# A change to a kernel

A Trainium2 kernel in raw Bass. Each change is traced through the code before it is run; then its result is given, and at the end why.

## The inputs

From the reference program:

~~~python
D_MODEL = 1024
BATCH = 1
SEQ = 256
DEPTH = 1
PLE_DIM = 256
EPS = 1e-6
RET_HEADS = 4
RET_DK = 128
RET_DV = 128
RET_CHUNK = 128
SWA_HEADS = 8
SWA_KV_HEADS = 2
SWA_GROUP = SWA_HEADS // SWA_KV_HEADS
SWA_HD = 64
WINDOW = 128
N_GROUPS = 4
EXPERTS_PER_GROUP = 8
N_EXPERTS = N_GROUPS * EXPERTS_PER_GROUP
EXPERT_FF = 256
TOP_K = 2
RET_QK = RET_HEADS * RET_DK
RET_V = RET_HEADS * RET_DV
SWA_Q = SWA_HEADS * SWA_HD
SWA_KV = SWA_KV_HEADS * SWA_HD
IN_SPLITS = (RET_QK, RET_QK, RET_V, RET_V, SWA_Q, SWA_KV, SWA_KV, D_MODEL, D_MODEL)
IN_WIDTH = sum(IN_SPLITS)
DEPTH_2 = 2
CTX_LEN = 256
GRID_W = 64
N_BRANCHES = 3
NA_HEADS = 8
NA_HEAD_DIM = 64
NA_WIDTH = NA_HEADS * NA_HEAD_DIM
NA_WIN_H = 8
NA_WIN_W = 16
GM_GROUPS = 4
GM_CHUNK = 128
GM_GROUP_DIM = 128
GM_WIDTH = GM_GROUPS * GM_GROUP_DIM
MLA_HEADS = 8
MLA_Q_RANK = 256
MLA_KV_RANK = 128
MLA_NOPE = 64
MLA_ROPE = 32
MLA_V = 64
MLA_QK = MLA_NOPE + MLA_ROPE
ROPE_AXIS_PAIRS = MLA_ROPE // 4
ROPE_THETA = 10000.0
def setup_inputs(seed=0):
    out = dict(first_inputs(seed))
    for name, value in second_inputs(seed + 1).items():
        if name != "x":
            out[name + "_2"] = value
    return out
def setup_inputs(seed=0):
    import zlib
    import numpy as np
    out = dict(_drawn_inputs(seed))
    spreads = {}
    factors = {'ret_gn_g': 3.67,
     'q_norm_g': 4.237,
     'k_norm_g': 4.325,
     'b_router_group': 3.081,
     'b_router_expert': 2.678,
     'ple_gate_norm_g': 8.0,
     'ple_norm_g': 6.32,
     'ctx_2': 3.168,
     'g_norm1_2': 8.0,
     'g_norm2_2': 5.313,
     'na_q_gain_2': 8.0,
     'na_k_gain_2': 8.0,
     'na_rpb_2': 43.308,
     'gm_ln_g_2': 8.0,
     'gm_ln_b_2': 8.0,
     'gm_b_s_2': 8.0,
     'mla_cq_gain_2': 8.0,
     'mla_ckv_gain_2': 8.0,
     'mla_w_uq_2': 2.936,
     'mla_q_gain_2': 8.0,
     'mla_k_gain_2': 8.0,
     'attn_sinks': 8.0}
    for name, (base, spread) in spreads.items():
        noise = np.random.default_rng([zlib.crc32(name.encode()), seed]).standard_normal(out[name].shape)
        drawn = base * np.exp(spread * noise) if base else spread * noise
        out[name] = jnp.asarray(drawn.astype(out[name].dtype))
    for name, factor in factors.items():
        out[name] = (out[name] * factor).astype(out[name].dtype)
    return out
~~~

## The kernel

This version passes the check below. Parts that the changes do not touch are left out, as marked.

~~~python
from contextlib import ExitStack
import numpy as np
import concourse.bass as bass
from concourse import mybir
F32 = mybir.dt.float32
F32R = mybir.dt.float32r
ALU = mybir.AluOpType
ACT = mybir.ActivationFunctionType
AX = mybir.AxisListType
P = 128
D = 1024
KD = D // P
S = 256
ST = S // P
# ... lines 15 to 24 left out
MLA_H, MLA_QK, MLA_NOPE, MLA_ROPE, MLA_V = 8, 96, 64, 32, 64
# ... lines 26 to 40 left out
LC_G, LC_B, LC_WS, LC_BS, N_LC = 0, 512, 1024, 1536, 2048
RING = 3
# ... lines 43 to 46 left out
GROUPS_F = 4
# ... lines 48 to 53 left out
MT = MOD_COLS // P
MOD_TILES = 6 * KD
class Plan:
# ... lines 57 to 83 left out
    def chunk(self, block, k0, kn, c0, cn, end, tile):
# ... lines 85 to 193 left out
    plan.tile("n_ffn", "act")
# ... lines 195 to 203 left out
        L = f"B{l}"
# ... lines 205 to 246 left out
def program(nc, t, out):
    plan = make_plan(t)
    ctx = ExitStack()
    with ctx:
# ... lines 251 to 257 left out
        def sem(name):
            return ctx.enter_context(nc.semaphore(name))
        X = sb("X", [P, KD, 2 * S])
        HH = sb("HH", [P, KD, 2 * S], F32R)
        HL = sb("HL", [P, KD, 2 * S], F32R)
# ... lines 263 to 268 left out
        TMP = sb("TMP", [P, 2, 512])
        CST = sb("CST", [P, 3, P])
        VEC = sb("VEC", [P, N_VEC])
        LC = sb("LC", [P, N_LC])
# ... lines 273 to 275 left out
        SM = sb("SM", [P, 320])
# ... lines 277 to 279 left out
        IDENT, ONES, BLK = CST[:, 0, :], CST[:, 1, :], CST[:, 2, :]
# ... lines 281 to 293 left out
        NS = cut(4096, KD, 512)
        NS2 = cut(0, KD, 512)
# ... lines 296 to 308 left out
        MR = SM[:, 224:224 + 2 * MT]
# ... lines 310 to 312 left out
        BMOD = VEC[:, VEC_AT["bmod"][0]:VEC_AT["bmod"][0] + 96]
        PL = cut(0, KD, S)
        PLSQ = cut(2048, KD, S)
        loaded_in = sem("loaded_in")
        landed = [sem(f"weights_landed{i}") for i in range(RING)]
# ... lines 318 to 323 stand in the diff
        act_step, dve_step = sem("act_step"), sem("dve_step")
        squares, rstd, scaled, normed = sem("squares"), sem("rstd"), sem("scaled"), sem("normed")
        silu_c, modded, evac = sem("silu_c"), sem("modded"), sem("evacuated")
        masked = sem("ret_masked")
        ret_done = sem("retention_done")
# ... lines 329 to 335 left out
        merged, merged_hi, merged_split = sem("merged"), sem("merged_high"), sem("merged_split")
# ... lines 337 to 347 left out
        hid_hi, hid_ready, x_ready, gv_ready = sem("hid_high"), sem("hid_ready"), sem("x_ready"), sem("gv_ready")
# ... lines 349 to 357 left out
        def lens(l):
            T = 2 * S if l == 0 else S
            return dict(
# ... lines 361 to 363 left out
                MK=BR[:, :].rearrange("p (h n) -> p h n", h=MLA_H),
# ... lines 365 to 379 left out
        def chunk_views(i):
            b, k0, kn, c0, cn = plan.chunks[i]
            _, _, kt, cols = plan.blocks[b]
            src = ring[:, b % RING, 0:kt * cols].rearrange("p (k n) -> p k n", k=kt)[:, k0:k0 + kn, c0:c0 + cn]
# ... lines 384 to 427 left out
        def dense_units(q, k, v, y, T, bias):
            units = []
            for qt in range(T // P):
                k0, nk = (0, 512) if qt < ST else (S, S)
# ... lines 432 to 467 left out
        def _(sp):
            for dst, src in ((X[:, :, 0:S], t["xT"].rearrange("(k p) n -> p k n", p=P)),
                             (VEC[:, :], t["vec"]), (CST[:, :, :], t["cst"])):
                sp.dma_start(dst, src).then_inc(loaded_x, 16)
            def wait_used(n):
                kind, count = plan.block_end[plan.blocks[n][0]]
                sp.wait_ge(tile_ready if kind == "tile" else lo_done, count)
            def load_block(n, fresh=False):
                name, src, kt, cols = plan.blocks[n]
                if n >= RING and not fresh:
                    wait_used(n - RING)
                sp.dma_start(ring[:, n % RING, 0:kt * cols].rearrange("p (k n) -> p k n", k=kt),
                             src.rearrange("(k p) n -> p k n", p=P)).then_inc(landed[n % RING], 16)
            for n in range(RING):
                load_block(n)
            for dst, src in ((BR[:, 0:3584], t["mask1"]), (SM[0:1, 256:256 + 36], t["b_r"]),
# ... lines 484 to 487 left out
                sp.dma_start(dst, src).then_inc(loaded_in, 16)
# ... lines 489 to 550 left out
            for k in range(0, KD, 2):
                sp.wait_ge(x_ready, X_UPDATES - KD + k + 2)
                sp.dma_start(out[k * P:k * P + 2 * P].rearrange("(k p) n -> p k n", p=P), X[:, k:k + 2, 0:S]
# ... lines 554 to 556 left out
        def _(gp):
            gp.wait_ge(tile_ready, plan.tile_at["B0out7"] + 1)
# ... lines 559 to 561 left out
                if n >= 2:
                    gp.wait_ge(mod2_used, n - 1)
                gp.dma_start(MW2[:, n % 2, :], t["w_mod2"][n]).then_inc(mw2_landed[n % 2], 16)
            gp.wait_ge(mod2_used, MOD_TILES)
            gp.dma_start(BR[:, :], t["na_bias"][1]).then_inc(bias1_loaded, 16)
# ... lines 567 to 573 stand in the diff
                ph[0] += 1
                pe.drain().then_inc(phase["pe"], 1)
                for e in ("act", "dve"):
                    pe.wait_ge(phase[e], ph[0])
            def open_tile(name):
                n = plan.tile_at[name]
                if n >= ACC:
                    reader, count = plan.freed[plan.tiles[n - ACC][0]]
                    pe.wait_ge(freed[reader], count)
                return PS[:, n % ACC, :]
            def weights(name):
                n = plan.block_at[name]
                _, _, kt, cols = plan.blocks[n]
                pe.wait_ge(landed[n % RING], 16 * (n // RING + 1))
                return ring[:, n % RING, 0:kt * cols].rearrange("p (k n) -> p k n", k=kt)
            def fm(W, tile, c0, M, rhs, kt, T):
                bank = open_tile(tile)
                for k in range(kt):
                    mm = pe.matmul(bank[0:M, 0:T], W[:, k, c0:c0 + M], rhs(k), start=(k == 0), stop=(k == kt - 1))
                mm.then_inc(tile_ready, 1)
            def split_weights():
                i = c["chunk"]
                c["chunk"] += 1
# ... lines 597 to 603 left out
            def fm3(tile, T, x=None):
                bank = open_tile(tile)
# ... lines 606 to 611 left out
                mm.then_inc(tile_ready, 1)
            def fm3_first(tiles, T):
                banks = [open_tile(tile) for tile in tiles]
                W = [split_weights() for _ in tiles]
                for k in range(KD):
                    pe.wait_ge(normed, waits.pop(0))
                    for bank, w in zip(banks, W):
                        mm = product(bank[:, 0:T], [part[:, k, :] for part in w], (HH[:, k, 0:T], HL[:, k, 0:T]),
                                     k, k == 0, k == KD - 1)
                        if k == KD - 1:
                            mm.then_inc(tile_ready, 1)
            def tm3(name, n, cols):
                banks = [open_tile(f"{name}{j}") for j in range(n)]
                for q in range(4):
                    W = split_weights()
                    for j in range(n):
# ... lines 628 to 632 left out
                        if q == 3:
                            mm.then_inc(tile_ready, 1)
                    if q < 3:
                        mm.then_inc(part_used, 1)
            def tm3_small(name, n, cols, bias=None):
                W = split_weights()
                for j in range(n):
                    at = slice(j * P, j * P + P)
                    bank = open_tile(f"{name}{j}")
                    for k in range(KD):
                        if waits:
                            pe.wait_ge(normed, waits.pop(0))
                        mm = product(bank[:, 0:cols], (HH[:, k, at], HL[:, k, at]), [w[:, k, :] for w in W], k,
                                     k == 0, k == KD - 1 and bias is None)
                    if bias is not None:
                        mm = pe.matmul(bank[:, 0:cols], ONES[0:1, :], bias, start=False, stop=True)
                    mm.then_inc(tile_ready, 1)
            def norm_sums(tile, n, sq, T, lhs=None):
                bank = open_tile(tile)
                for k in range(n):
                    c["squares"] += 1
# ... lines 654 to 659 stand in the diff
                    waits.append(c["normed"])
            def ns(T, where=NS):
                return lambda k: where[:, k, 0:T]
            def head_sums(tiles):
                for name in tiles:
                    bank = open_tile(name)
                    pe.wait_ge(hn_sq, c["hn"] + 1)
                    pe.matmul(bank[:, :], BLK, SQ[:, c["hn"] % 2, :], start=True, stop=True).then_inc(tile_ready, 1)
                    c["hn"] += 1
            def attention(units):
                u0 = c["unit"]
                c["unit"] += len(units)
# ... lines 672 to 708 left out
            def merge(L, n, T):
                for b in range(n):
                    yh, yl = branch_parts(b, T)
                    for hf in range(2):
                        for j in range(4):
                            fm3(f"{L}gate{b}{hf}{j}", T)
                        for j in range(4):
# ... lines 716 to 719 left out
                            for k in range(4):
                                if hf == 0 and j == 0:
                                    c["branch"] += 1
                                    pe.wait_ge(branch_split, c["branch"])
                                mm = product(bank[:, 0:T], [w[:, k, at] for w in W], (yh[:, k, :], yl[:, k, :]), k,
                                             k == 0, k == 3)
                            mm.then_inc(tile_ready, 1)
            def project_out(L, T):
                for j in range(KD):
                    if j == 0:
                        for k in range(KD):
                            c["merged"] += 1
                            out_waits.append(c["merged"])
                    fm3(f"{L}out{j}", T, lambda k: merged_parts(k, T))
            pe.wait_ge(loaded_x, 48)
            norm_sums("n_mix", KD, ns(S), S)
            h_ready(1)
            fm3_first([f"sq{j}" for j in range(FIRST)], S)
            for j in range(FIRST, 4):
                fm3(f"sq{j}", S)
# ... lines 740 to 753 left out
            def ret_scores(hd):
                bank = open_tile(f"ret_s{hd}")
                pe.matmul(bank[:, 0:S], RK[:, hd, 0:P], RQ[:, hd, :], start=True, stop=True)
                pe.matmul(bank[:, S:S + P], RK[:, hd, P:S], RQ[:, hd, P:S], start=True, stop=True
                          ).then_inc(tile_ready, 1)
            ret_scores(0)
            for hd in range(RET_H):
                if hd + 1 < RET_H:
                    ret_scores(hd + 1)
                bank = open_tile(f"ret_y{hd}")
                pe.wait_ge(masked, hd + 1)
                pe.matmul(bank[:, 0:S], RV[:, 0, hd * P:hd * P + P], RSM[:, hd % 2, 0:S], start=True, stop=False)
                pe.matmul(bank[:, P:S], RV[:, 1, hd * P:hd * P + P], RSM[:, hd % 2, S:S + P], start=False, stop=True
                          ).then_inc(tile_ready, 1)
            pe.wait_ge(evac, 1)
            yr = YR.rearrange("p h n -> p (h n)")
            for j in range(2):
                pe.matmul(open_tile(f"ret_mean{j}"), ONES, yr[:, j * 512:j * 512 + 512], start=True, stop=True
                          ).then_inc(tile_ready, 1)
            for j in range(2):
                bank = open_tile(f"ret_var{j}")
                pe.wait_ge(varsq, j + 1)
                pe.matmul(bank, ONES, SQ[:, j, :], start=True, stop=True).then_inc(tile_ready, 1)
            next_phase()
            attention(swa_units())
# ... lines 779 to 785 stand in the diff
            def gate_up(x, q0, q_mod):
                for q in range(4):
                    pe.wait_ge(moe_lo, q0 + q + 1 if isinstance(q0, int) else q0(q + 1))
                    W = moe_chunk(q_mod + q, q)[1:]
                    bank = PS[:, GU_BANKS[x.j][q // 2], (q % 2) * S:(q % 2) * S + S]
# ... lines 791 to 823 left out
                fm(W, f"ple{j}", j * P, P, lambda k: PIN[:, k, :], 2, S)
            norm_sums("n_pleg", KD, ns(S), S)
            h_ready(1)
            fm3_first(["pleg0", "pleg1"], S)
            for j in range(1, KD):
# ... lines 829 to 840 stand in the diff
                    behind = norms_behind(l, name) if name in ("q", "cq", "u") else {}
                    for j in range(n):
                        fm3(f"{L}{name}{j}", T)
                        for norm_tile, _ in behind.get(j, []):
                            _, sq, lhs, _, _ = items[int(norm_tile[6:])]
                            bank = open_tile(norm_tile)
                            for k, x in enumerate(sq):
                                c["hn"] += 1
                                pe.wait_ge(hn_sq, c["hn"])
                                mm = pe.matmul(bank[:, 0:x.shape[-1]], lhs, x, start=(k == 0),
                                               stop=(k == len(sq) - 1))
                            mm.then_inc(tile_ready, 1)
# ... lines 853 to 863 left out
                for q in range(T // P):
                    bank = open_tile(f"{L}mix{q}")
                    for g in range(GM_G):
                        pe.matmul(bank[:, g * P:g * P + P], b["GV"][:, q, g * P:g * P + P],
                                  LC[:, LC_WS + g * P:LC_WS + g * P + P], start=True, stop=False)
                        mm = pe.matmul(bank[:, g * P:g * P + P], ONES[0:1, :],
                                       LC[0:1, LC_BS + g * P:LC_BS + g * P + P], start=False, stop=True)
                    mm.then_inc(tile_ready, 1)
# ... lines 872 to 876 left out
                def raw(i):
                    bank, hd = open_tile(f"{L}raw{i}"), i % MLA_H
# ... lines 879 to 886 left out
                    mm.then_inc(tile_ready, 1)
                raw(0)
                for i in range(2 * MLA_H):
# ... lines 890 to 892 left out
                    bank = open_tile(f"{L}ss{i}")
                    pe.wait_ge(ml_sq, c["ml"] + i + 1)
                    pe.matmul(bank[0:MLA_QK, 0:Ti], ONES[0:MLA_QK, 0:MLA_QK], SQ[0:MLA_QK, i % 2, 0:Ti], start=True,
                              stop=True).then_inc(tile_ready, 1)
                    bank = open_tile(f"{L}rx{i}")
                    pe.wait_ge(freed["dve"], plan.freed[f"{L}raw{i}"][1])
                    src = b["MQ"][0:MLA_QK, i, 0:S] if i < MLA_H else b["MK"][0:MLA_QK, i - MLA_H, 0:S]
                    pe.matmul(bank[0:MLA_QK, 0:S], ROT, src, start=True, stop=True).then_inc(tile_ready, 1)
                c["ml"] += 2 * MLA_H
                for j in range(4):
                    bank = open_tile(f"{L}mv{j}")
                    pe.matmul(bank, b["CKV"][:, 0, j * P:j * P + P],
                              Wk[:, 0, MLA_H * MLA_QK:MLA_H * MLA_QK + 512], start=True, stop=True
                              ).then_inc(tile_ready, 1)
                next_phase()
                attention(mla_units(l))
# ... lines 909 to 915 stand in the diff
                        fm3_first([f"{L}up{j}" for j in range(FIRST)], T)
                    for j in range(0 if g else FIRST, GT):
                        fm3(f"{L}up{g * GT + j}", T)
                def down_group(g):
                    pe.wait_ge(hid_ready, FFN // P * l + GT * g + GT)
                    for j in range(KD):
                        fm3(f"{L}down{g}_{j}", T, lambda k: hidden(g, k, T))
                for g in range(GROUPS_F):
# ... lines 924 to 926 left out
                down_group(GROUPS_F - 1)
            next_phase()
        @block.scalar
        def _(act):
            ph = [0]
            c = dict(step=0, squares=0, rstd=0, hn=0, hnr=0, ml=0, unit=0, gate=0, x=0, chunk=0, scaled=0, merged=0)
# ... lines 933 to 937 left out
            def step(ins):
                c["step"] += 1
                ins.then_inc(act_step, 1)
                act.wait_ge(act_step, c["step"])
            def split(name):
                while c["chunk"] < plan.split_by[plan.tile_at[name]]:
                    i = c["chunk"]
                    c["chunk"] += 1
                    b = plan.chunks[i][0]
                    act.wait_ge(landed[b % RING], 16 * (b // RING + 1))
                    if i >= BUFS:
                        kind, count = plan.chunk_end[i - BUFS]
                        act.wait_ge(tile_ready if kind == "tile" else part_used, count)
                    src, hi, _ = chunk_views(i)
                    act.activation(hi, src, ACT.Copy).then_inc(hi_done, 1)
            def bank(name):
                split(name)
                act.wait_ge(tile_ready, plan.tile_at[name] + 1)
                return bank_of(name)
            def inverse_root(name, r, inv, T, M=P):
                act.activation(r, bank(name)[0:M, 0:T], ACT.Ln, bias=VEC[0:M, 0:1], scale=inv
                               ).then_inc(freed["act"], 1)
                act.wait_ge(freed["act"], plan.freed[name][1])
                return act.activation(r, r, ACT.Exp, scale=-0.5)
            def ln_exp():
                act.preload_act_table_set("natural_log_exp_and_others")
            def norm(tile, n, src, sq, T, inv, x_tiles=None, r=0):
                ln_exp()
                for k in range(n):
                    if x_tiles:
                        split(x_tiles(k))
                        c["x"] += 1
                        act.wait_ge(x_ready, c["x"])
                    act.activation(sq(k), src(k), ACT.Square).then_inc(squares, 1)
                inverse_root(tile, R[:, r, 0:T], inv, T).then_inc(rstd, 1)
            def norm_high(T, shift=None, where=NS):
                for k in range(KD):
                    for st in range(T // S):
                        at = slice(st * S, st * S + S)
                        c["scaled"] += 1
                        act.wait_ge(scaled, c["scaled"])
                        if shift is None:
                            act.activation(HH[:, k, at], where[:, k, at], ACT.Copy).then_inc(norm_hi, 1)
                        else:
                            act.activation(HH[:, k, at], where[:, k, at], ACT.Identity, bias=shift(st, k)
# ... lines 983 to 985 left out
            def attention(units):
                u0 = c["unit"]
                c["unit"] += len(units)
# ... lines 989 to 1020 left out
            def merge(L, ys, Y, T):
                n = len(ys)
                def merged_high(k):
                    c["merged"] += 1
                    act.wait_ge(merged, c["merged"])
                    act.activation(merged_parts(k, T)[0], Y[:, k, 0:T], ACT.Copy).then_inc(merged_hi, 1)
# ... lines 1027 to 1055 left out
            for j in range(4):
                if j < 3:
                    act.activation(SQ[:, j % 2, :], qk[:, j * 512:j * 512 + 512], ACT.Square).then_inc(hn_sq, 1)
# ... lines 1059 to 1074 left out
            act.drain().then_inc(evac, 1)
            yr = YR.rearrange("p h n -> p (h n)")
            for j in range(2):
                act.wait_ge(centred, j + 1)
                act.activation(SQ[:, j, :], yr[:, j * 512:j * 512 + 512], ACT.Square).then_inc(varsq, 1)
            for j in range(2):
                inverse_root(f"ret_var{j}", R[:, j, :], 1.0 / RET_D, 512).then_inc(rstd, 1)
# ... lines 1082 to 1087 left out
            def moe_high(which, count, c_, q_mod, free):
# ... lines 1089 to 1091 left out
                src, hi, _ = moe_chunk(q_mod, c_)
                act.activation(hi, src, ACT.Copy).then_inc(moe_hi, 1)
            split("router1")
            act.wait_ge(tile_ready, plan.tile_at["router1"] + 1)
# ... lines 1096 to 1136 left out
            norm("n_pleg", KD, lambda k: X[:, k, 0:S], lambda k: NS[:, k, 0:S], S, 1.0 / D, lambda k: "ple7")
            norm_high(S)
            act.wait_ge(freed["act"], plan.freed["ple7"][1])
            for k in range(KD):
                act.activation(PLSQ[:, k, :], PL[:, k, :], ACT.Square).then_inc(squares, 1)
            for j in range(8):
                if j == 2:
                    ln_exp()
                    inverse_root("n_ple", R[:, 1, 0:S], 1.0 / D, S).then_inc(rstd, 1)
                name = f"pleg{j}"
                split(name)
                if j >= 4:
                    act.wait_ge(gate_used, j - 3)
                evacuate(name, SG[:, j % 4, 0:S], ACT.Sigmoid, T=S)
            for l in range(2):
                L, b = f"B{l}", lens(l)
                T = b["T"]
                norm(f"{L}n1", KD, lambda k: X[:, k, :], lambda k: NS[:, k, :], 512, 1.0 / D,
                     lambda k: f"pleg{k}" if l == 0 else f"B0down{GROUPS_F - 1}_{k}")
                norm_high(512, lambda st, k: MOD[:, l, k, st:st + 1])
                items, h0 = norm_items(l), c["hn"]
                def square_items(i):
                    for x, sq in zip(items[i][0], items[i][1]):
                        act.activation(sq, x, ACT.Square).then_inc(hn_sq, 1)
                def project(name, dst, T, n=4, func=ACT.Copy):
                    behind = norms_behind(l, name) if name in ("q", "cq", "u") else {}
                    for j in range(n):
                        norms = [int(tile[6:]) for tile, _ in behind.get(j, [])]
# ... lines 1165 to 1167 left out
                        for i in norms:
# ... lines 1169 to 1172 left out
                            inverse_root(f"{L}norm{i}", R[:, 1 - i % 2, 0:T_i], items[i][3], T_i
# ... lines 1174 to 1189 left out
                step(act.activation(rs, mv, ACT.Ln, bias=EPS_COL))
# ... lines 1191 to 1193 left out
                c["hn"] += len(items)
# ... lines 1195 to 1198 left out
                def square(i):
                    Ti = T if i < MLA_H else 512
                    act.activation(SQ[0:MLA_QK, i % 2, 0:Ti], bank(f"{L}raw{i}")[0:MLA_QK, 0:Ti], ACT.Square
                                   ).then_inc(ml_sq, 1)
                square(0)
                for i in range(2 * MLA_H):
# ... lines 1205 to 1207 left out
                    if i >= 2:
                        act.wait_ge(ml_done, c["ml"] + i - 1)
                    inverse_root(f"{L}ss{i}", R[0:MLA_QK, i % 2, 0:Ti], 1.0 / MLA_QK, Ti, MLA_QK
                                 ).then_inc(ml_rstd, 1)
                c["ml"] += 2 * MLA_H
# ... lines 1213 to 1218 left out
                norm(f"{L}n2", KD, lambda k: X[:, k, 0:T], lambda k: NS2[:, k, 0:T], T, 1.0 / D,
                     lambda k: f"{L}out{k}")
                norm_high(T, lambda st, k: MOD[:, l, 24 + k, st:st + 1], NS2)
# ... lines 1222 to 1224 left out
                def up(g):
                    for j in range(GT):
                        name = f"{L}up{g * GT + j}"
                        split(name)
# ... lines 1229 to 1234 left out
                        act.activation(hidden(g, j, T)[0], relu, ACT.Square).then_inc(hid_hi, 1)
                def down(g):
                    for j in range(KD):
                        split(f"{L}down{g}_{j}")
                for g in range(GROUPS_F):
                    up(g)
                    if g:
                        down(g - 1)
                if l:
                    down(GROUPS_F - 1)
            next_phase()
# ... lines 1246 to 1252 stand in the diff
                for e in ("pe", "act"):
                    dve.wait_ge(phase[e], ph[0])
            def step(ins):
                c["step"] += 1
                ins.then_inc(dve_step, 1)
                dve.wait_ge(dve_step, c["step"])
            def split(name):
                while c["chunk"] < plan.split_by[plan.tile_at[name]]:
                    c["chunk"] += 1
                    dve.wait_ge(hi_done, c["chunk"])
                    src, hi, lo = chunk_views(c["chunk"] - 1)
                    dve.tensor_tensor(lo, src, hi, ALU.subtract).then_inc(lo_done, 1)
            def bank(name):
                split(name)
                dve.wait_ge(tile_ready, plan.tile_at[name] + 1)
                return bank_of(name)
            def own(name):
                dve.wait_ge(freed["dve"], plan.freed[name][1])
# ... lines 1271 to 1276 stand in the diff
                    dve.scalar_tensor_tensor(out=dst(k), in0=src(k), scalar=gain(k), in1=R[:, r, 0:T],
                                             op0=ALU.mult, op1=ALU.mult).then_inc(normed, 1)
                c["normed"] += n
            def norm_split(T, gain, shift=None, where=NS):
                wait_rstd()
                parts = [(st, k) for k in range(KD) for st in range(T // S)]
                def scale(st, k):
                    at = slice(st * S, st * S + S)
                    dve.scalar_tensor_tensor(out=where[:, k, at], in0=X[:, k, at], scalar=gain(st, k), in1=R[:, 0, at],
                                             op0=ALU.mult, op1=ALU.mult).then_inc(scaled, 1)
                def rest(st, k):
                    at = slice(st * S, st * S + S)
                    c["nh"] += 1
                    dve.wait_ge(norm_hi, c["nh"])
                    if shift is None:
                        ins = dve.tensor_tensor(HL[:, k, at], where[:, k, at], HH[:, k, at], ALU.subtract)
                    else:
                        ins = dve.scalar_tensor_tensor(out=HL[:, k, at], in0=where[:, k, at], scalar=shift(st, k),
                                                       in1=HH[:, k, at], op0=ALU.add, op1=ALU.subtract)
                    ins.then_inc(normed, 1)
# ... lines 1297 to 1302 left out
                c["normed"] += len(parts)
            def norm_modulated(T, n, l, shift_tile, where=NS):
                norm_split(T, lambda st, k: MA[:, n, st, k:k + 1],
                           lambda st, k: MOD[:, l, shift_tile + k, st:st + 1], where)
            def attention(units):
                u0 = c["unit"]
                c["unit"] += len(units)
                def maxima(u):
# ... lines 1311 to 1314 left out
                    if x["sink"] is None:
                        dve.tensor_reduce(nm, s, AX.X, ALU.max, negate=True).then_inc(negmax, 1)
                        return
                    step(dve.tensor_reduce(m, s, AX.X, ALU.max))
                    dve.tensor_scalar(nm, m, x["sink"], -1.0, ALU.max, ALU.mult).then_inc(negmax, 1)
                def normalise(u):
# ... lines 1321 to 1324 left out
                    if x["sink"] is not None:
                        step(dve.tensor_tensor(total, total, ESINK[:, g % N_P:g % N_P + 1], ALU.add))
# ... lines 1327 to 1337 left out
            def merge(L, ys, Y, T):
                n = len(ys)
                def merged_rest(k):
                    c["merged_hi"] += 1
                    dve.wait_ge(merged_hi, c["merged_hi"])
                    hi, lo = merged_parts(k, T)
                    dve.tensor_tensor(lo, Y[:, k, 0:T], hi, ALU.subtract).then_inc(merged_split, 1)
                for b in range(n):
                    for j in range(4):
                        split(f"{L}gate{b}0{j}")
                        c["branch"] += 1
                        dve.wait_ge(branch_hi, c["branch"])
# ... lines 1350 to 1352 left out
                    for hf in range(2):
                        for j in range(4):
# ... lines 1355 to 1362 left out
                            if b:
                                ins = dve.tensor_tensor(y, y, TMP[:, j % 2, 0:T], ALU.add)
                                if b == n - 1:
                                    c["merged"] += 1
                                    ins.then_inc(merged, 1)
                                    dve.wait_ge(merged, c["merged"])
                                    if hf:
                                        merged_rest(j)
                                else:
                                    step(ins)
                for j in range(4):
                    merged_rest(4 + j)
            def route(j):
# ... lines 1376 to 1381 left out
                col = {n: r[:, i:i + 1] for n, i in dict(gmax=49, gw=50, best=51, m1=104, m2=105, dist=106,
                                                         ratio=107, s=108, w1=110, w2=111).items()}
                def first_of_max(out, v, m, pri, tmp):
                    step(dve.tensor_reduce(m, v, AX.X, ALU.max))
                    step(dve.scalar_tensor_tensor(out=tmp, in0=v, scalar=m, in1=pri, op0=ALU.is_equal, op1=ALU.mult))
                    step(dve.tensor_reduce(col["best"], tmp, AX.X, ALU.max))
                    step(dve.tensor_scalar(out, tmp, col["best"], None, ALU.is_equal))
# ... lines 1389 to 1391 left out
                step(dve.tensor_scalar(e8, r[:, 4:12], r[:, 52:53], None, ALU.mult))
                for g in range(1, N_GROUPS):
                    step(dve.scalar_tensor_tensor(out=e8, in0=r[:, 4 + 8 * g:12 + 8 * g], scalar=r[:, 52 + g:53 + g],
                                                  in1=e8, op0=ALU.mult, op1=ALU.add))
                oh1, oh2 = r[:, 80:88], r[:, 88:96]
                first_of_max(oh1, e8, col["m1"], pri8, r[:, 72:80])
                step(dve.scalar_tensor_tensor(out=r[:, 96:104], in0=oh1, scalar=NEG, in1=e8, op0=ALU.mult, op1=ALU.add))
# ... lines 1399 to 1401 left out
                step(dve.reciprocal(col["gw"], r[:, 48:49]))
                step(dve.tensor_scalar(col["s"], col["ratio"], 1.0, None, ALU.add))
                step(dve.reciprocal(col["s"], col["s"]))
                step(dve.tensor_tensor(col["w1"], col["s"], col["gw"], ALU.mult))
                step(dve.tensor_tensor(col["w2"], col["w1"], col["ratio"], ALU.mult))
                c8 = r[:, 112:120]
                step(dve.tensor_scalar(c8, oh1, col["w1"], None, ALU.mult))
                step(dve.scalar_tensor_tensor(out=c8, in0=oh2, scalar=col["w2"], in1=c8, op0=ALU.mult, op1=ALU.add))
                for g in range(N_GROUPS):
                    ins = dve.tensor_scalar(SM[:, 64 + 32 * j + 8 * g:72 + 32 * j + 8 * g], c8, r[:, 52 + g:53 + g],
                                            None, ALU.mult)
                ins.then_inc(combined, 1)
            dve.wait_ge(loaded_x, 48)
            for name, dim in (("qn_g", SWA_D), ("naq_0", NA_D), ("naq_1", NA_D), ("mq_0", MLA_QK), ("mq_1", MLA_QK)):
# ... lines 1416 to 1421 stand in the diff
                split(f"sk{j}")
            for j in range(ST):
                split(f"sv{j}")
            qk = QK.rearrange("p j n -> p (j n)")
            for i in range(3):
                split(f"hn1_{i}")
# ... lines 1428 to 1431 left out
            c["hn"] = 3
            for name in four("rq") + four("rk") + ["rv0", "rv1"] + four("rg"):
                split(name)
            next_phase()
            dve.wait_ge(loaded_in, 16 * 7)
            for hd in range(RET_H):
                name = f"ret_s{hd}"
                ps = bank(name)
                if hd >= 2:
                    dve.wait_ge(tile_ready, plan.tile_at[f"ret_y{hd - 2}"] + 1)
# ... lines 1442 to 1445 left out
            for j in range(2):
                name = f"ret_mean{j}"
                at = slice(j * 512, j * 512 + 512)
                dve.scalar_tensor_tensor(out=yr[:, at], in0=bank(name), scalar=-1.0 / RET_D, in1=yr[:, at],
                                         op0=ALU.mult, op1=ALU.add).then_inc(freed["dve"], 1)
# ... lines 1451 to 1455 left out
            split("Agate000")
            wait_rstd(2)
            for hd in range(RET_H):
                r = R[:, hd // 2, (hd % 2) * S:(hd % 2) * S + S]
                step(dve.scalar_tensor_tensor(out=YR[:, hd, :], in0=YR[:, hd, :], scalar=vec("ret_g", hd), in1=r,
                                              op0=ALU.mult, op1=ALU.mult))
                dve.scalar_tensor_tensor(out=YR[:, hd, :], in0=YR[:, hd, :], scalar=vec("ret_b", hd),
                                         in1=RG[:, hd, :], op0=ALU.add, op1=ALU.mult).then_inc(ret_done, 1)
            YA = BR[:, 0:KD * S].rearrange("p (k n) -> p k n", k=KD)
            merge("A", [YR, YS], YA, S)
            for j in range(KD):
                name = f"Aout{j}"
                dve.tensor_tensor(X[:, j, 0:S], X[:, j, 0:S], bank(name)[:, 0:S], ALU.add).then_inc(freed["dve"], 1)
# ... lines 1469 to 1474 stand in the diff
            def moe_rest(count, c_, q_mod):
                dve.wait_ge(moe_hi, count)
                src, hi, lo = moe_chunk(q_mod, c_)
                dve.tensor_tensor(lo, src, hi, ALU.subtract).then_inc(moe_lo, 1)
            split("router1")
# ... lines 1480 to 1484 left out
            def weigh(x, e):
# ... lines 1486 to 1490 left out
                for f in range(FT):
                    ins = dve.tensor_tensor(sg[:, f, :], sg[:, f, :], row, ALU.mult)
                ins.then_inc(moe_weighed, 1)
# ... lines 1494 to 1496 left out
            def modulation(r, landed_count, steps):
# ... lines 1498 to 1501 left out
                dve.tensor_tensor_reduce(out=JUNK[:, :], in0=MW[:, m, :], in1=SC[:, st, :], scale=1.0, scalar=0.0,
                                         op0=ALU.mult, op1=ALU.add, accum_out=MR[:, r:r + 1]).then_inc(mod_step, 1)
            def modulated(e, steps):
                dve.wait_ge(mod_step, steps)
                for st in range(2):
                    dst = MOD_FLAT[:, bass.ds(e * (2 * MT), 2 * MT)].rearrange("p (m s) -> p m s", s=2)[:, :, st]
                    src = MR.rearrange("p (m s) -> p m s", s=2)[:, :, st]
                    ins = dve.tensor_tensor(dst, src, BMOD[:, bass.ds(e * MT, MT)], ALU.add)
                ins.then_inc(mod_acc, 1)
# ... lines 1511 to 1542 left out
            dve.wait_ge(moe_used, MOE_CHUNKS)
            for d in range(KD):
                y = PS[:, 4 + d // 2, (d % 2) * S:(d % 2) * S + S]
                dve.tensor_tensor(X[:, d, 0:S], X[:, d, 0:S], y, ALU.add).then_inc(x_ready, 1)
            c["x"] += KD
# ... lines 1548 to 1554 stand in the diff
                split(f"pleg{j}")
                dve.wait_ge(freed["act"], plan.freed[f"pleg{j}"][1])
                dve.tensor_tensor(TMP[:, j % 2, 0:S], SG[:, j % 4, 0:S], PL[:, j, :], ALU.mult).then_inc(gate_used, 1)
                dve.wait_ge(gate_used, j + 1)
# ... lines 1559 to 1564 stand in the diff
                    for s in range(2 if n == 0 or l == 0 else 1):
                        step(dve.scalar_tensor_tensor(out=MA[:, n, s, :], in0=MOD[:, l, tile:tile + KD, s], scalar=1.0,
                                                      in1=VEC[:, at:at + KD], op0=ALU.add, op1=ALU.mult))
            gains(0)
            for l in range(2):
                L, b = f"B{l}", lens(l)
                T = b["T"]
                def residual(name, j, tile, last=True):
                    for s in range(T // S):
                        at = slice(s * S, s * S + S)
                        ins = dve.scalar_tensor_tensor(out=X[:, j, at], in0=bank(name)[:, at],
                                                       scalar=MOD[:, l, tile + j, s:s + 1], in1=X[:, j, at],
                                                       op0=ALU.mult, op1=ALU.add)
                        if s < T // S - 1:
                            step(ins)
                    ins.then_inc(freed["dve"], 1)
                    if last:
                        own(name)
                        c["x"] += 1
                        dve.nop().then_inc(x_ready, 1)
                split(f"{L}n1")
# ... lines 1586 to 1588 left out
                def project(name, n=4):
                    behind = norms_behind(l, name) if name in ("q", "cq", "u") else {}
                    for j in range(n):
                        split(f"{L}{name}{j}")
                        for tile, _ in behind.get(j, []):
                            i = int(tile[6:])
                            split(tile)
                            dve.wait_ge(hn_rstd, c["hn"] + 1)
                            for x, (gain, k) in zip(items[i][0], items[i][4]):
                                w = x.shape[-1]
                                ins = dve.scalar_tensor_tensor(out=x, in0=x, scalar=vec(gain, k),
                                                               in1=R[:, 1 - i % 2, 0:w], op0=ALU.mult, op1=ALU.mult)
                            ins.then_inc(hn_done, 1)
                            c["hn"] += 1
# ... lines 1603 to 1607 left out
                for q_ in range(T // P):
                    split(f"{L}gv{q_}")
                    dve.wait_ge(freed["act"], plan.freed[f"{L}gv{q_}"][1])
                    step(dve.bn_stats(SM[:, 192:198], b["GV"][:, q_, :]))
                    ins = dve.bn_aggr(mv[:, q_, :], SM[:, 192:198])
                    if q_ < T // P - 1:
                        step(ins)
                    else:
                        ins.then_inc(gv_stats, 1)
# ... lines 1617 to 1620 left out
                def gating_norm(q_):
# ... lines 1622 to 1624 left out
                    ins = dve.tensor_tensor(v, v, LC[:, LC_B:LC_B + 512], ALU.add)
                    if q_ < T // P - 1:
                        step(ins)
                    else:
                        ins.then_inc(gv_ready, 1)
                split(f"{L}u0")
                dve.wait_ge(gv_rstd, l + 1)
                for q_ in range(T // P):
                    gating_norm(q_)
                    if q_ == 1:
                        split(f"{L}u0")
# ... lines 1636 to 1647 left out
                def scale(i):
                    Ti = T if i < MLA_H else 512
                    name = f"{L}raw{i}"
                    dve.wait_ge(ml_sq, c["ml"] + i + 1)
# ... lines 1652 to 1654 left out
                def rotate(i):
# ... lines 1656 to 1661 left out
                    step(dve.tensor_tensor(x[:, 0:S], x[:, 0:S], COS, ALU.mult))
                    step(dve.tensor_tensor(x[:, 0:S], x[:, 0:S], tmp, ALU.add))
                    dve.wait_ge(ml_rstd, c["ml"] + i + 1)
# ... lines 1665 to 1670 left out
                c["ml"] += 2 * MLA_H
                next_phase()
                attention(mla_units(l))
                next_phase()
# ... lines 1675 to 1680 stand in the diff
                steps2 = [(n, st) for n in range(MOD_TILES) for st in range(2 if n < 2 * KD else 1)]
                def modulate_next():
                    if l or c["mod2"] == len(steps2):
                        return
                    n, st = steps2[c["mod2"]]
                    c["mod2"] += 1
                    if c["mod2"] == 1:
                        dve.wait_ge(silu_again, 1)
                    else:
                        dve.wait_ge(mod2_step, c["mod2"] - 1)
                    if st == 0:
                        dve.wait_ge(mw2_landed[n % 2], 16 * (n // 2 + 1))
                    dve.tensor_tensor_reduce(out=JUNK[:, :], in0=MW2[:, n % 2, :], in1=SC2[:, st, :], scale=1.0,
                                             scalar=0.0, op0=ALU.mult, op1=ALU.add,
                                             accum_out=MOD[:, 1, n, st:st + 1]).then_inc(mod2_step, 1)
                    if c["mod2"] == len(steps2) or steps2[c["mod2"]][0] > n:
                        dve.wait_ge(mod2_step, c["mod2"])
                        dve.nop().then_inc(mod2_used, 1)
                def up(g):
# ... lines 1700 to 1704 left out
                    for j in range(GT):
                        name = f"{L}up{g * GT + j}"
                        split(name)
# ... lines 1708 to 1714 left out
                        modulate_next()
                    rest(GT - 1)
                def down(g):
                    for j in range(KD):
# ... lines 1719 to 1724 stand in the diff
                    if g:
                        down(g - 1)
                down(GROUPS_F - 1)
                if l == 0:
                    b1 = VEC_AT["bmod"][0] + MOD_TILES
                    for st, n in ((0, MOD_TILES), (1, 2 * KD)):
                        step(dve.tensor_tensor(MOD[:, 1, 0:n, st], MOD[:, 1, 0:n, st], VEC[:, b1:b1 + n], ALU.add))
# ... lines 1732 to 1735 left out
def constants():
# ... lines 1737 to 1744 left out
    ret = np.where(diff[:, None, :] >= 0, np.exp(np.maximum(diff, 0)[:, None, :] * lg[None, :, None]), 0.0)
# ... lines 1746 to 1749 left out
    swa = np.where(((rel >= 0) & (rel < P))[:, None, :], -slopes[None, :, None] * rel[:, None, :], NEG)
# ... lines 1751 to 1827 left out
~~~

## The check

Each version is built for the chip and then run in the instruction-level simulator with its race detector on. The run must end, and the outputs must be finite and agree with the reference within bounds. A version can fail by a data race, a semaphore race, a deadlock, NaN or inf, wrong values, a read of memory that it has not written, or a refusal by the build. The simulator fills memory that was never written with NaN and refuses most reads of bytes that still belong to an earlier tile.

## Change 1, to the kernel above

~~~diff
--- before.py
+++ after.py
@@ -318,6 +318,7 @@
         loaded_x = sem("loaded_x")
         part_used, hi_done, lo_done = sem("part_used"), sem("chunk_high_done"), sem("chunk_split")
         norm_hi = sem("norm_high_done")
+        summed = sem("squares_summed")
         tile_ready = sem("tile_ready")
         freed = {"act": sem("tile_freed_by_act"), "dve": sem("tile_freed_by_dve")}
         phase = {e: sem(f"phase_{e}") for e in ("pe", "act", "dve")}
@@ -567,7 +568,7 @@
         @block.tensor
         def _(pe):
             ph = [0]
-            c = dict(squares=0, normed=0, evac=0, hn=0, ml=0, unit=0, merged=0, chunk=0, branch=0)
+            c = dict(squares=0, summed=0, normed=0, evac=0, hn=0, ml=0, unit=0, merged=0, chunk=0, branch=0)
             out_waits = []
             waits = []
             def next_phase():
@@ -654,6 +655,14 @@
                     pe.wait_ge(squares, c["squares"])
                     mm = pe.matmul(bank[:, 0:T], ONES, sq(k), start=(k == 0), stop=(k == n - 1))
                 mm.then_inc(tile_ready, 1)
+            def norm_tail(tile, sq, T):
+                bank = open_tile(tile)
+                c["summed"] += 1
+                pe.wait_ge(summed, c["summed"])
+                pe.matmul(bank[:, 0:T], ONES, sq(0), start=True, stop=False)
+                c["squares"] += KD
+                pe.wait_ge(squares, c["squares"])
+                pe.matmul(bank[:, 0:T], ONES, sq(KD - 1), start=False, stop=True).then_inc(tile_ready, 1)
             def h_ready(streams):
                 for k in range(KD):
                     c["normed"] += streams
@@ -779,7 +788,7 @@
             next_phase()
             merge("A", 2, S)
             project_out("A", S)
-            norm_sums("n_ffn", KD, ns(S, NS2), S)
+            norm_tail("n_ffn", ns(S, NS2), S)
             h_ready(1)
             tm3_small("router", ST, 36, SM[0:1, 256:256 + 36])
             Y = [PS[:, 4 + d // 2, (d % 2) * S:(d % 2) * S + S] for d in range(KD)]
@@ -829,12 +838,12 @@
                 if j > 1:
                     fm3(f"pleg{j}", S)
                 if j == 1:
-                    norm_sums("n_ple", KD, lambda k: PLSQ[:, k, :], S)
+                    norm_tail("n_ple", lambda k: PLSQ[:, k, :], S)
                     c["normed"] += KD
             for l in range(2):
                 L, b = f"B{l}", lens(l)
                 T = b["T"]
-                norm_sums(f"{L}n1", KD, ns(512), 512)
+                norm_tail(f"{L}n1", ns(512), 512)
                 h_ready(2)
                 items = norm_items(l)
                 def project(name, T, n=4):
@@ -909,7 +918,7 @@
                 next_phase()
                 merge(L, 3, T)
                 project_out(L, T)
-                norm_sums(f"{L}n2", KD, ns(T, NS2), T)
+                norm_tail(f"{L}n2", ns(T, NS2), T)
                 h_ready(T // S)
                 def up(g):
                     if g == 0:
@@ -1246,7 +1255,8 @@
         @block.vector
         def _(dve):
             ph = [0]
-            c = dict(step=0, rstd=0, scaled=0, hn=0, ml=0, unit=0, merged=0, merged_hi=0, branch=0, normed=0, x=0, chunk=0, nh=0, mod2=0)
+            c = dict(step=0, rstd=0, scaled=0, hn=0, ml=0, unit=0, merged=0, merged_hi=0, branch=0, normed=0, x=0, chunk=0,
+                     nh=0, mod2=0, squares=0)
             def next_phase():
                 ph[0] += 1
                 dve.drain().then_inc(phase["dve"], 1)
@@ -1271,6 +1281,14 @@
             def wait_rstd(n=1):
                 c["rstd"] += n
                 dve.wait_ge(rstd, c["rstd"])
+            def add_square(k, T, where):
+                dve.wait_ge(squares, c["squares"] + k + 1)
+                ins = dve.tensor_tensor(where[:, 0, 0:T], where[:, 0, 0:T], where[:, k, 0:T], ALU.add)
+                if k < KD - 2:
+                    step(ins)
+                else:
+                    ins.then_inc(summed, 1)
+                    c["squares"] += KD
             def norm(n, src, dst, T, gain, r=0):
                 wait_rstd()
                 for k in range(n):
@@ -1416,6 +1434,7 @@
                 step(dve.tensor_scalar(vec(name), vec(name), dim ** -0.5, None, ALU.mult))
             split("n_mix")
             norm_split(S, lambda st, k: vec("mix_g", k))
+            c["squares"] += KD
             for j in range(4):
                 split(f"sq{j}")
             for j in range(SWA_KV):
@@ -1469,6 +1488,8 @@
                 own(name)
                 c["x"] += 1
                 dve.nop().then_inc(x_ready, 1)
+                if j >= 2:
+                    add_square(j - 1, S, NS2)
             split("n_ffn")
             norm_split(S, lambda st, k: vec("ffn_g", k), where=NS2)
             step(dve.memset(TMP[:, 0, :], 0.0))
@@ -1548,7 +1569,10 @@
             dve.wait_ge(x_ready, c["x"])
             split("n_pleg")
             norm_split(S, lambda st, k: vec("pleg_g", k))
+            c["squares"] += KD
             split("n_ple")
+            for k in range(1, KD - 1):
+                add_square(k, S, PLSQ)
             norm(KD, lambda k: PL[:, k, :], lambda k: PL[:, k, :], S, lambda k: vec("ple_g", k), r=1)
             dve.wait_ge(normed, c["normed"])
             for j in range(KD):
@@ -1559,6 +1583,8 @@
                 dve.tensor_tensor(X[:, j, 0:S], X[:, j, 0:S], TMP[:, j % 2, 0:S], ALU.add).then_inc(x_ready, 1)
                 c["x"] += 1
                 dve.wait_ge(x_ready, c["x"])
+                if j >= 2:
+                    add_square(j - 1, 2 * S, NS)
             def gains(l):
                 for n, (g, tile) in enumerate(((f"g1_{l}", 8), (f"g2_{l}", 32))):
                     at = VEC_AT[g][0]
@@ -1675,6 +1701,8 @@
                 merge(L, [b["YN"], b["U"], b["YM"]], b["Y"], T)
                 for j in range(KD):
                     residual(f"{L}out{j}", j, 16)
+                    if j >= 2:
+                        add_square(j - 1, T, NS2)
                 split(f"{L}n2")
                 norm_modulated(T, 1, l, 24, NS2)
                 hid0 = FFN // P * l
@@ -1719,6 +1747,8 @@
                         if g:
                             own(f"{L}down{g - 1}_{j}")
                         residual(f"{L}down{g}_{j}", j, 40, last=g == GROUPS_F - 1)
+                        if g == GROUPS_F - 1 and l == 0 and j >= 2:
+                            add_square(j - 1, 2 * S, NS)
                         modulate_next()
                 for g in range(GROUPS_F):
                     up(g)
~~~

### Trace

**Step 1. Hunks in order.**
- `summed`: a new semaphore.
- PE counter dict: gains `summed=0`.
- `norm_tail(tile, sq, T)` on PE: waits `summed`, multiplies `sq(0)`, waits `squares` for the whole norm, multiplies `sq(KD - 1)`, increments `tile_ready`.
- `n_ffn`, `n_ple`, `B{l}n1` and `B{l}n2` move from `norm_sums` to `norm_tail`; `n_mix` and `n_pleg` stay.
- DVE counter dict: gains `squares=0`.
- `add_square(k, T, where)` on DVE: waits `squares`, adds block k into block 0, then steps or increments `summed`.
- DVE adds 8 to `c["squares"]` after `n_mix`.
- DVE `Aout` loop: `add_square(j - 1, S, NS2)` for j >= 2.
- DVE `n_pleg`: adds 8; then adds over `PLSQ` for k = 1..6.
- DVE `pleg` loop: `add_square(j - 1, 2 * S, NS)` for j >= 2.
- DVE out loop of each layer: adds in `NS2`. Last down group of layer 0: adds in `NS`.

**Step 2. Does the arithmetic still sum all eight blocks?** `add_square` runs with k = 1..6, so block 0 becomes squares 0 through 6. PE multiplies block 0 with `start=True, stop=False`, then block 7 with `start=False, stop=True`. Eight blocks are summed, each once. Both matmuls write the same bank columns, and only the first opens the group.

**Step 3. Do the counts agree across engines?** ACT increments `squares` 8 times per norm, in the order n_mix, n_pleg after n_ffn, then PLSQ, B0n1, B0n2, B1n1, B1n2. The DVE base is 8 at n_ffn, 16 before n_pleg, 24 at n_ple, 32 at B0n1, 40 at B0n2, 48 at B1n1 and 56 at B1n2. PE counts eight per norm through either helper. `summed` rises once per tailed norm, at k = 6, and PE waits for 1, 2, 3 and so on. The numbers match.

**Step 4. Is the in-place chain on DVE ordered?** The Trainium skill, on the Vector engine, says that its pipeline drain does not make a same-engine read after write safe. Here each add with k < 6 goes through `step`, which waits `dve_step` for that very instruction. The first add, k = 1, waits for base + 2, so ACT's squares 0 and 1 have both completed. The last add carries `summed`, which PE awaits. Later DVE writes of block 0 (`scale` in `norm_split`) come after `wait_rstd()`, and `rstd` follows the tile that read block 0. Ordered.

**Step 5. The `Aout` loop: can DVE block ACT?** At j = 2 DVE has signalled `x_ready` for tiles 0, 1 and 2, then waits `squares` >= 8 + 1 + 1 = 10, that is ACT's k = 1. ACT's interleaved norm does `split(x_tiles(k))`, awaits `x_ready`, then squares. DVE's `bank("Aout2")` already passed `split` for tile 2, so ACT had produced all high parts needed through tile 1. Square 1 then needs only the `x_ready` already given. At j = 7 the wait is 15, ACT's k = 6, met likewise. The printed call for n_ffn itself is left out; the form follows `norm(f"{L}n2", ..., lambda k: f"{L}out{k}")`, which is printed. For B0n2 and B1n2 that same argument holds.

**Step 6. n_ple: does DVE wait on something behind it?** DVE waits 26..31 on `squares`. ACT issues the eight PLSQ squares straight after `norm_high(S)` and the `ple7` wait, before its gate loop. `norm_high` needs `scaled`, which DVE issued in `norm_split` earlier. PE reaches `norm_tail("n_ple")` after pleg0 and pleg1, whose weights DVE splits before the adds. ACT's `inverse_root("n_ple")` at j == 2 then gets its tile. No cycle in this place.

**Step 7. The `pleg` loop: where does ACT issue the B0n1 squares?** ACT's order is the loop `for j in range(8)` with `evacuate(f"pleg{j}")`, and only after all eight trips `norm(f"{L}n1", ...)` for l = 0. Inside that loop stands `if j >= 4: act.wait_ge(gate_used, j - 3)`. So ACT at j = 4, 5, 6 and 7 needs `gate_used` of 1, 2, 3 and 4.

On DVE, trip j does the product `...then_inc(gate_used, 1)`, waits `gate_used` >= j + 1, adds into X with `x_ready`, then from j = 2 calls `add_square(j - 1, 2 * S, NS)`.
- j = 0: `gate_used` = 1, no add.
- j = 1: `gate_used` = 2, no add.
- j = 2: `gate_used` = 3, then `add_square(1)` waits `squares` >= 32 + 1 + 1 = 34.

All squares through PLSQ give 32. Values 33 and 34 come from B0n1 with k = 0 and 1, which stand behind ACT's whole gate loop.

**Step 8. Can ACT reach them while DVE is held?** ACT can at best pass j = 4, 5 and 6 with `gate_used` = 3. At j = 7 it waits for 4. The fourth increment belongs to DVE trip j = 3, which follows the blocked `add_square(1)`. DVE therefore waits for ACT's 34th square, and ACT waits for DVE's fourth gate. The DVE wait `gate_used` >= j + 1 confirms that the count starts at zero with one increment per trip. ACT may halt even sooner if the pleg3 weights are not split, since `split(f"pleg{j}")` on DVE is also behind; that depends on the left-out plan but only moves the halt earlier. The interleaving valid in step 5 does not exist here, because ACT squares tile k only after evacuating all of pleg0..7. `SG[:, j % 4]` is the four-slot buffer that forces the wait. The cycle is closed on every schedule.

**Step 9. Remaining place: layer 0 last down group.** ACT skips `down(GROUPS_F - 1)` when l is 0, and `norm("B1n1")` splits `B0down3_k` itself, so squares interleave with residuals there as in step 5. This place has no such cycle. Operands of the new `tensor_tensor` are SBUF views starting at the same partition.

**Step 10. Weighing.** Sums, counts and the in-place ordering hold. The `pleg` loop holds a certain circular wait: DVE trip 2 on `squares` >= 34 against ACT trip 7 on `gate_used` >= 4. Nothing printed fails earlier, so the run is expected to stop there without reaching the second part.

Verdict before the run: it deadlocks (chance of passing: 3 in 100).

### Result

The version deadlocked.

~~~text
DeadlockException: Deadlock detected!
simulate(): machine quiescent with 42 timeline(s) still parked — deadlock:
  core 0 I-13046: parked on SemWait { wait: SyncWait { sync_type: semaphore, id: 110, ant_name: Some("tile_ready"), wait_mode: sem_ge_imm, wait_value: Some(97), wait_reg: None }, receive_overhead_ns: 8 }
  core 0 I-16843: parked on SemWait { wait: SyncWait { sync_type: semaphore, id: 118, ant_name: Some("squares"), wait_mode: sem_ge_imm, wait_value: Some(34), wait_reg: None }, receive_overhead_ns: 7 }
  core 0 I-249: parked on SemWait { wait: SyncWait { sync_type: semaphore, id: 107, ant_name: Some("chunk_split"), wait_mode: sem_ge_imm, wait_value: Some(62), wait_reg: None }, receive_overhead_ns: 0 }
  core 0 I-3503: parked on SemWait { wait: SyncWait { sync_type: semaphore, id: 107, ant_name: Some("chunk_split"), wait_mode: sem_ge_imm, wait_value: Some(62), wait_reg: None }, receive_overhead_ns: 29 }
[cut]
~~~

## Trying a fix

Steps 7 and 8 found it: `squares` >= 34 is DVE's `add_square(1, 2 * S, NS)` in trip 2. The `tile_ready` 97 and `chunk_split` 62 waits likely show step 8's earlier halt; the message is cut. The adds must follow all eight gate trips; other printed loops interleave.

~~~diff
--- before.py
+++ after.py
@@ -1584,6 +1584,6 @@
                 c["x"] += 1
                 dve.wait_ge(x_ready, c["x"])
-                if j >= 2:
-                    add_square(j - 1, 2 * S, NS)
+            for k in range(1, KD - 1):
+                add_square(k, 2 * S, NS)
             def gains(l):
                 for n, (g, tile) in enumerate(((f"g1_{l}", 8), (f"g2_{l}", 32))):
~~~

After trip 7 every weight split, `gate_used` increment and `x_ready` that ACT needs has been given, so ACT leaves its gate loop and issues squares 33 to 40. The six adds still wait for 34 to 39 and raise `summed` once, so no count changes. The remaining risk is a fault in B0n2, B1n1 or B1n2, which the first run never reached; their printed loops give `x_ready` before each wait, so a pass is likely. Chance of passing: 88 in 100.

The patched version passed the check.

The pass confirms that the six adds can follow the gate loop, with every count kept, and that the later norms end as well; the patched version was not run on a chip. The patch cures the circular wait. It gives up the overlap of the `B0n1` adds with the gates, which ACT's program order allows only after ACT has evacuated `pleg7`. The try's "must follow all eight gate trips" is too strict: by the printed order, once DVE's trip 7 has passed its wait on `freed["act"]`, ACT has left its gate loop and holds `x_ready` for tiles 0 to 6, so the six adds could stand there too; that was not run. The reading of the `tile_ready` and `chunk_split` waits rests partly on the left-out plan, and the try says likely.

## Why change 1 failed

The rule, from the code: on in-order queues a wait must not precede, on its own engine, what its increment depends on.

Before the change, in the printed lines, only PE waited for `squares`, in `norm_sums`. DVE went through all its gate trips and met the norm's result at `wait_rstd()`, so ACT could always leave its gate loop.

A chip would hang too; not run.

The trace in hindsight. The verdict was right, and steps 7 and 8 decided it. Step 8 put the fourth gate first and named the unsplit pleg3 weights as an earlier halt; the message makes an earlier halt on unsplit weights likely, without naming the tile. Step 10 names only the gate wait of ACT's trip 7, which ACT then likely never reached. The patched version keeps the adds of `n_ffn`, `n_ple`, the second norms and the last down group where change 1 put them and passes, so the places of steps 5, 6 and 9 hold in the simulator. Step 5 rested on the left-out `n_ffn` call, and step 8's earlier halt on the left-out plan.

To carry over. When a change makes one engine wait for another, find where the awaited increments stand in the other engine's program, and list every wait between its present place and there that the first engine must satisfy later, itself or through a third engine.
